# A change to a kernel

A Trainium2 kernel in raw Bass. Each change is traced through the code before it is run; then its result is given, and at the end why.

## The inputs

From the reference program:

~~~python
D_MODEL = 1024
BATCH = 1
SEQ = 256
DEPTH = 1
ATT_Q_HEADS = 8
ATT_KV_HEADS = 2
ATT_HEAD_DIM = 64
WINDOW = 128
ATT_BLOCK = 128
GLA_HEADS = 4
GLA_DK = 64
GLA_DV = 128
GLA_GATE_RANK = 16
GLA_GATE_NORMALIZER = 16.0
GLA_CHUNK = 64
N_EXPERTS = 32
TOP_K = 4
D_EXPERT = 1024
SWIGLU_LIMIT = 7.0
SWIGLU_ALPHA = 1.702
MOE_BLOCK = 128
NORM_EPS = 1e-6
ATT_WIDTH = ATT_Q_HEADS * ATT_HEAD_DIM
ATT_KV_WIDTH = ATT_KV_HEADS * ATT_HEAD_DIM
GLA_K_WIDTH = GLA_HEADS * GLA_DK
GLA_V_WIDTH = GLA_HEADS * GLA_DV
MIX_WIDTH = ATT_WIDTH + GLA_V_WIDTH
IN_SPLITS = (ATT_WIDTH, ATT_KV_WIDTH, ATT_KV_WIDTH, GLA_K_WIDTH, GLA_K_WIDTH, GLA_V_WIDTH, GLA_V_WIDTH, GLA_GATE_RANK)
IN_WIDTH = 2 * ATT_WIDTH + 2 * ATT_KV_WIDTH + 2 * GLA_K_WIDTH + 2 * GLA_V_WIDTH + GLA_GATE_RANK - ATT_WIDTH
HEAD_DIM = 64
D_MIX = D_MODEL
RG_WIDTH = 3 * D_MIX // 8
HG_WIDTH = 3 * D_MIX // 8
SC_WIDTH = D_MIX - RG_WIDTH - HG_WIDTH
RG_HEADS = RG_WIDTH // HEAD_DIM
HG_HEADS = HG_WIDTH // HEAD_DIM
def setup_inputs(seed=0):
    out = dict(first_inputs(seed))
    for name, value in second_inputs(seed + 1).items():
        if name != "x":
            out[name + "_2"] = value
    for name, value in third_inputs(seed + 2).items():
        if name != "x":
            out[name + "_3"] = value
    return out
def setup_inputs(seed=0):
    import zlib
    import numpy as np
    out = dict(_drawn_inputs(seed))
    spreads = {}
    factors = {'rg_b_r_2': 8.0, 'rg_b_i_2': 5.813}
    for name, (base, spread) in spreads.items():
        noise = np.random.default_rng([zlib.crc32(name.encode()), seed]).standard_normal(out[name].shape)
        drawn = base * np.exp(spread * noise) if base else spread * noise
        out[name] = __import__('jax').numpy.asarray(drawn.astype(out[name].dtype))
    for name, factor in factors.items():
        out[name] = (out[name] * factor).astype(out[name].dtype)
    return out
~~~

## The kernel

This version passes the check below. Parts that the changes do not touch are left out, as marked.

~~~python
from contextlib import ExitStack
import numpy as np
import concourse.bass as bass
from concourse import mybir
F32 = mybir.dt.float32
F32R = mybir.dt.float32r
I32 = mybir.dt.int32
ALU = mybir.AluOpType
ACT = mybir.ActivationFunctionType
AX = mybir.AxisListType
MUL, ADD, SUB, MAX, MIN = ALU.mult, ALU.add, ALU.subtract, ALU.max, ALU.min
T = 256
# ... lines 13 to 32 left out
def const_arrays():
# ... lines 34 to 68 left out
    def rope(pos):
        ang = pos.astype(f32)[:, None] * freq
        co, si = np.cos(ang).T.astype(f32), np.sin(ang).T.astype(f32)
# ... lines 72 to 114 left out
class Plan:
    def __init__(self, nc, ctx, A, out):
        self.nc, self.ctx, self.A, self.out = nc, ctx, A, out
        self.counts, self.t, self.n_tiles = {}, {}, 0
        self.V, self.plist = {}, {}
# ... lines 120 to 136 left out
        self.drains, self.held, self.before, self.of = {}, {}, {}, {}
# ... lines 138 to 163 left out
    def mark(self, name, *key):
        self.sem(name)
        self.counts[name].value[key] = self.counts[name].n
    def mm(self, *key):
        return self.at("mm_done", *key)
    def act(self, *key):
        return self.at("act_done", *key)
    def dve(self, *key):
        return self.at("dve_done", *key)
    def pool(self, *key):
        return self.at("pool_done", *key)
# ... lines 175 to 178 left out
    def DVE(self, *key, frees=None):
        return self.up("dve_done", *key, frees=frees)
    def POOL(self, *key):
        return self.up("pool_done", *key)
# ... lines 183 to 204 left out
        src, a, b, _, _ = self.loads[j]
# ... lines 206 to 239 left out
def met(k, e, *name, of=("mm_done", "unit_done", "act_done", "dve_done", "pool_done")):
    for flag in of:
        e.wait_ge(*k.at(flag, "meet", *name))
def meet(k, e, own, *name):
    for flag in own:
        k.mark(flag, "meet", *name)
    met(k, e, *name)
PE_, ACT_, DVE_, POOL_ = ("mm_done", "unit_done"), ("act_done",), ("dve_done",), ("pool_done",)
# ... lines 248 to 264 left out
        src, a, b, _, _ = k.loads[j]
# ... lines 266 to 324 left out
def turn_rows_pe(k, e, nm, src="unit", done=None):
# ... lines 326 to 335 left out
def upper_act(k, e, nm, gain, bias, hi, n=KC, key="hi", frees=False):
    for c in range(n):
        if c % 2 == 0:
            e.wait_ge(*k.mm(nm, "turn", c // 2))
        src = k.got(nm, "turn", c // 2)[:, c % 2 * 256:(c % 2 + 1) * 256]
# ... lines 341 to 343 left out
        elif bias is None:
            e.activation(hi[:, c, :], src, ACT.Copy, scale=gain[:, c:c + 1]).then_inc(*inc)
        else:
            e.activation(hi[:, c, :], src, ACT.Identity, bias=bias[:, c:c + 1], scale=gain[:, c:c + 1]).then_inc(*inc)
def value_dve(k, e, nm, gain, bias, c, *key):
    x, src = k.t["x"][:, c, :], k.got(nm, "turn", c // 2)[:, c % 2 * 256:(c % 2 + 1) * 256]
    inc = k.DVE(*key, frees=(nm, "turn", c // 2))
    if bias is None:
        e.tensor_scalar(x, src, gain[:, c:c + 1], None, MUL).then_inc(*inc)
    else:
        e.tensor_scalar(x, src, gain[:, c:c + 1], bias[:, c:c + 1], MUL, ADD).then_inc(*inc)
def lower_dve(k, e, nm, gain, bias, hi, lo):
    x = k.t["x"]
    for i in range(4):
# ... lines 358 to 361 left out
        for c in (2 * i, 2 * i + 1):
            value_dve(k, e, nm, gain, bias, c)
# ... lines 364 to 366 left out
    e.activation(out, src, ACT.Square, scale=1.0 / 32, accum_out=k.t["quart"][:, 2 * b + h:2 * b + h + 1]).then_inc(*k.ACT(nm, "sq", b, h))
# ... lines 368 to 412 left out
def add_normed_dve(k, e, nm, src, row, frees=None):
# ... lines 414 to 494 left out
        q = 32 * i
        e.matmul(k.bank(e, nm, "wide", i)[:, 0:256], pick[q:q + 32, :], rt[q:q + 32, :]).then_inc(*k.MM(nm, "wide", i))
def to_fm_pe(k, e, nm, tmp, ncol):
    for c in range(ncol):
        bank = k.bank(e, nm, c)
        for b in range(2):
            t = e.transpose(bank[:, b * 128:(b + 1) * 128], tmp[:, b, c * 128:(c + 1) * 128], k.cc("ident"))
        t.then_inc(*k.MM(nm, c))
def to_fm_act(k, e, nm, dst, ncol):
    for c in range(ncol):
        e.wait_ge(*k.mm(nm, c))
        e.activation(dst[:, c, :], k.got(nm, c)[:, 0:256], ACT.Copy).then_inc(*k.ACT(nm, c, frees=(nm, c)))
def to_tok_pe(k, e, nm, src):
    for b in range(2):
        for i in range(2):
            bank = k.bank(e, nm, b, i)
            for c in range(4):
                t = e.transpose(bank[:, c * 128:(c + 1) * 128], src[:, 4 * i + c, b * 128:(b + 1) * 128], k.cc("ident"))
            t.then_inc(*k.MM(nm, b, i))
def to_tok_act(k, e, nm, dst):
    for b in range(2):
        for i in range(2):
            e.wait_ge(*k.mm(nm, b, i))
            e.activation(dst[:, b, i * 512:(i + 1) * 512], k.got(nm, b, i)[:, :], ACT.Copy).then_inc(*k.ACT(nm, b, i, frees=(nm, b, i)))
def silu_dve(k, e, out, z, tmp, scale):
# ... lines 520 to 534 stand in the diff
        t = e.memset(k.t[nm + a], 0.0).then_inc(*k.POOL(nm, a))
def decay_views(k, nm, n, h):
    W = n * 256
    r = 64 if h <= 32 else 2 * h
    v = lambda a: a.rearrange("p (n h) -> p n h", h=2 * h)
    return W // (2 * h), r, v
def decay_dve(k, e, nm, q, kk, g, n, S, between=None):
    W = n * 256
    for r in (64, 128, 256):
        e.tensor_tensor_scan(k.t[f"{nm}P{r}"], k.cc(f"r{r}")[:, 0:W], flat(g), 0.0, MUL, ADD).then_inc(*k.DVE())
    e.wait_ge(*k.dve())
    for li in range(10):
        if li < 8:
            h = LEVELS[li + 1]
            nb, r, v = decay_views(k, nm, n, h)
            P, E = v(k.t[f"{nm}P{r}"]), v(k.t[f"{nm}E{(li + 1) % 2}"])
            e.wait_ge(*k.dve())
            e.tensor_tensor(E, P, P[:, :, h - 1:h].to_broadcast([128, nb, 2 * h]), SUB).then_inc(*k.DVE(nm, "E", li + 1))
        if 0 < li < 9:
            h, i = LEVELS[li], li % 2
            nb, r, v = decay_views(k, nm, n, h)
            E = v(k.t[f"{nm}E{i}"])
            if li >= 2:
                e.wait_ge(*k.mm(nm, "put", li - 2))
            e.wait_ge(*k.pool(nm, f"qe{i}"))
# ... lines 560 to 581 left out
    for li in range(9):
# ... lines 583 to 590 left out
def decay_pe(k, e, nm, q, kk, n, between=None):
    for li, h in enumerate(LEVELS):
# ... lines 593 to 610 left out
        k.mark("mm_done", nm, "put", li)
# ... lines 612 to 620 left out
def param_groups(A):
    one = [("b_ada", 6 * DM)] + [(n, DM) for n in ("g_pre_mix", "g_post_mix", "g_pre_ffn", "g_post_ffn")] \
        + [("b_gla_gate", 256), ("g_gla_norm", 128)]
    second = [(n, int(np.prod(A[n].shape))) for n in (
        "norm_mix_gain_2", "rg_conv_w_2", "rg_conv_b_2", "rg_b_r_2", "rg_b_i_2", "rg_lambda_2",
        "hg_lower_bounds_2", "sc_conv_w_2", "mix_out_gain_2", "norm_ffn_gain_2", "ffn_conv_w_2")]
# ... lines 627 to 631 left out
def lay_params(k, g, names, early, ctx):
# ... lines 633 to 640 left out
    for name, n, r0 in where:
        ap = flat_param(k.A, name)
        k.V[name] = PT[:, r0:r0 + (n + 127) // 128]
# ... lines 644 to 656 left out
    for out, src in k.plist[g][2]:
# ... lines 658 to 666 left out
def params_dve(k, e, g):
# ... lines 668 to 671 left out
    k.mark("dve_done", "params", g)
def start_act(k, e):
    A, t, n = k.A, k.t, 128
# ... lines 675 to 678 left out
def start_pool(k, e):
    A, t, n = k.A, k.t, 128
# ... lines 681 to 687 left out
    e.memset(t["S"].rearrange("p a b c -> p (a b c)"), 0.0).then_inc(*k.POOL("gla", "S"))
# ... lines 689 to 696 left out
    for out, src in ((t["wr"], wview(A["w_router"][0])), (t["b2"], A["b_mlp2"][0])):
# ... lines 698 to 716 left out
def ada_pe(k, e, i):
    bank = k.bank(e, "ada", i)
    for h in range(2):
        u, landed = k.raw_at(("ada", i, h))
        e.wait_ge(*landed)
        for q in range(4):
            c = 4 * h + q
            t = e.matmul(bank[32 * q:32 * q + 32, :], k.t["sc"][:, c:c + 1].to_broadcast([128, 32]), u[:, q, :], start=h == 0, stop=h == 1, skip_group_check=True)
        t.then_inc(*k.MM("ada", i, h))
def flip_pe(k, e, i):
    row = k.t[f"row{i % 2}"]
    if i in ROW_TILES:
        bank = k.bank(e, "gate", i)
# ... lines 730 to 742 left out
def gate_row_act(k, e, i):
    n, j = ROW_TILES[i]
    e.wait_ge(*k.mm("flip", i))
    e.activation(k.t[n][:, j * 512:(j + 1) * 512], k.got("gate", i)[:, :], ACT.Copy).then_inc(*k.ACT("grow", i, frees=("gate", i)))
# ... lines 747 to 781 left out
def first_act(k, e):
    e.wait_ge(*k.mm("c"))
    e.activation(k.t["sc"], k.got("c")[:, 0:KC], ACT.Tanh, scale=0.5).then_inc(*k.ACT("c"))
# ... lines 785 to 789 left out
def first_dve(k, e):
    t = k.t
    e.wait_ge(*k.act("c"))
    silu_dve(k, e, t["sc"], k.got("c")[:, 0:KC], t["sc"], 1.0)
    k.mark("dve_done", "c")
    k.drains[("c",)] = ("dve_done", k.counts["dve_done"].n)
# ... lines 796 to 798 left out
    e.tensor_tensor(t["mod"][:, 0:16], k.mod_bank[:, 0:16], k.V["b_ada"][:, 0:16], ADD).then_inc(*k.DVE())
    e.wait_ge(*k.dve())
    e.scalar_tensor_tensor(t["s1"], t["mod"][:, 8:16], 1.0, k.V["g_pre_mix"], ADD, MUL).then_inc(*k.DVE("mod", 0))
# ... lines 802 to 827 left out
def in_unit_act(k, e, n):
# ... lines 829 to 836 left out
    elif g == 4:
        e.activation(flat(t["gk"]), bank[:, :], ACT.Copy).then_inc(*inc)
    elif g == 9:
        e.activation(t["ga"], bank[0:16, 0:256], ACT.Copy).then_inc(*inc)
    elif g in (5, 6):
# ... lines 842 to 844 left out
    elif g in (7, 8):
# ... lines 846 to 848 left out
    elif g < 2:
# ... lines 850 to 863 left out
        src = bank[64 - half * 64:128 - half * 64, 0:256]
# ... lines 865 to 870 left out
def mixer_pe(k, e):
# ... lines 872 to 877 left out
    bank = k.bank(e, "gla", "gate")
# ... lines 879 to 881 left out
    m.then_inc(*k.MM("gla", "gate"))
# ... lines 883 to 917 left out
def gla_level_pe(k, e, l):
    Q, K_ = k.t[f"glaqe{l % 2}"], k.t[f"glake{l % 2}"]
    e.wait_ge(*k.dve("gla", "level", l))
    for c in range(2):
        banks = [k.bank(e, "gla", "score", l, c, par) for par in range(2)]
        for b in range(1 if l == 2 else 2):
            for par in range(2):
# ... lines 925 to 927 left out
                elif l == 1:
# ... lines 929 to 982 left out
def gla_keep_dve(k, e, l):
# ... lines 984 to 987 left out
    for c in range(2):
        e.wait_ge(*k.mm("gla", "score", l, c))
        for par in range(2):
# ... lines 991 to 995 left out
            elif l == 1:
# ... lines 997 to 1007 left out
def mixer_act(k, e):
# ... lines 1009 to 1018 left out
    e.activation(t["e1"], t["e1"], ACT.Ln, bias=1.0).then_inc(*k.ACT("gla", "ln"))
# ... lines 1020 to 1062 left out
def mixer_dve(k, e):
# ... lines 1064 to 1067 left out
    e.wait_ge(*k.mm("gla", "gate"))
    for j in range(2):
        e.tensor_scalar(t["g"][:, j, :], k.got("gla", "gate")[:, j * 256:(j + 1) * 256], k.V["b_gla_gate"][:, j:j + 1], None, ADD) \
            .then_inc(*(k.DVE("gla", "z", frees=("gla", "gate")) if j else k.DVE()))
# ... lines 1072 to 1100 left out
    for i in range(4):
        e.wait_ge(*k.mm("glan", "wide", i))
        e.scalar_tensor_tensor(t["og"][:, i, :], t["og"][:, i, :], k.V["g_gla_norm"][:, 0:1], k.got("glan", "wide", i)[:, 0:256], MUL, MUL) \
# ... lines 1104 to 1113 left out
    e.tensor_tensor(t["mod"][:, 24:40], k.mod_bank[:, 24:40], k.V["b_ada"][:, 24:40], ADD).then_inc(*k.DVE(frees=("mod",)))
    e.wait_ge(*k.dve())
    e.scalar_tensor_tensor(t["s2"], t["mod"][:, 32:40], 1.0, k.V["g_pre_ffn"], ADD, MUL).then_inc(*k.DVE())
# ... lines 1117 to 1168 left out
def swa_exp_act(k, e, x):
# ... lines 1170 to 1173 left out
    for i in range(2 * w):
        par, a = divmod(i, w)
        inc = k.ACT(frees=("swa", "s", x, par)) if a == w - 1 else k.ACT()
        e.activation(t[f"sap{x % 2}"][:, i * nk:(i + 1) * nk], k.got("swa", "s", x, par)[:, a * nk:(a + 1) * nk], ACT.Exp,
                     bias=t[f"smx{x}"][:, i:i + 1], accum_out=t[f"ssm{x}"][:, i:i + 1]).then_inc(*inc)
# ... lines 1179 to 1187 left out
def swa_diag_pool(k, e, x):
    w = 2 * swa_shape(x)[3]
    e.wait_ge(*k.dve("swa", "r", x))
    e.tensor_tensor(k.t[f"sdg{x}"], over(k.cc("ident"), w), along(k.t[f"ssm{x}"][:, 0:w], 128), MUL).then_inc(*k.POOL("swa", "d", x))
# ... lines 1192 to 1228 left out
    hi, src = swa_places(k, "m_hi", x)
# ... lines 1230 to 1233 left out
    hi, src = swa_places(k, "m_hi", x)
# ... lines 1235 to 1295 left out
def lay_block1(k, ctx):
# ... lines 1297 to 1304 left out
    sb("sc", 128, KC), sb("c", KC, 128), sb("mod", 128, 48)
# ... lines 1306 to 1391 left out
def route_rest_pe(k, e, c):
# ... lines 1393 to 1402 left out
    elif c == 1:
# ... lines 1404 to 1409 left out
    elif c == 3:
# ... lines 1411 to 1593 left out
def gate_dve(k, e, n):
# ... lines 1595 to 1600 left out
    for j in range(UPS[n]):
        bank = k.got("up", n, j)
        e.tensor_scalar(t[f"sx{j}"], bank[:, 0:512:2], 7.0, None, MIN).then_inc(*k.DVE("gate", "x", n, j))
        e.tensor_scalar(a[:, j * 256:(j + 1) * 256], bank[:, 1:512:2], 7.0, -7.0, MIN, MAX).then_inc(*k.DVE(frees=("up", n, j)))
    for j in range(UPS[n]):
        o = a[:, j * 256:(j + 1) * 256]
        e.wait_ge(*k.act("gate", n, j))
        e.scalar_tensor_tensor(t[f"sx{j}"], t[f"sh{j}"], 1.0, t[f"sx{j}"], ADD, MUL).then_inc(*k.DVE("gate", "half", n, j))
        e.wait_ge(*k.dve())
        e.scalar_tensor_tensor(o, o, 1.0, t[f"sx{j}"], ADD, MUL).then_inc(*(k.DVE("gate", n) if j == UPS[n] - 1 else k.DVE()))
def gate_act(k, e, n):
    for j in range(UPS[n]):
        before = [m for m in range(n) if UPS[m] > j]
        if before:
            e.wait_ge(*k.dve("gate", "half", before[-1], j))
        e.wait_ge(*k.dve("gate", "x", n, j))
        e.activation(k.t[f"sh{j}"], k.t[f"sx{j}"], ACT.Tanh, scale=0.851).then_inc(*k.ACT("gate", n, j))
def turn_a_pe(k, e, n):
    bank = k.bank(e, "aT", n)
    e.wait_ge(*k.dve("gate", n))
# ... lines 1621 to 1651 left out
def scatter_pe(k, e, n):
    t = k.t
    e.wait_ge(*k.act("Y", n))
    if SLIM[n]:
# ... lines 1656 to 1660 left out
        k.mark("mm_done", "scatter", n)
# ... lines 1662 to 1666 left out
    k.mark("mm_done", "scatter", n)
def scatter_dve(k, e, n, *key):
    e.wait_ge(*k.dve())
    if SLIM[n]:
        for q in range(4):
# ... lines 1672 to 1674 left out
            if key and q % 2:
                for b in range(2):
                    k.mark("dve_done", *key, b, q // 2)
# ... lines 1678 to 1683 left out
def experts_pe(k, e):
    for p in range(NE + 1):
        if p < NE:
            ups = {n: [k.bank(e, "up", n, j, hold=True) for j in range(UPS[n])] for n in OF[p]}
        for c in range(KC):
# ... lines 1689 to 1695 left out
            elif c == 3 and p >= 2:
                for n in OF[p - 2]:
                    scatter_pe(k, e, n)
            elif c == 4 and p + 1 < NE:
# ... lines 1700 to 1703 left out
            elif c == 6 and p + 1 < NE:
# ... lines 1705 to 1721 left out
    for flag in PE_:
        k.mark(flag, "meet", "experts")
    return past
def experts_act(k, e):
# ... lines 1726 to 1742 left out
    k.mark("act_done", "meet", "experts")
# ... lines 1744 to 1746 left out
def experts_dve(k, e):
# ... lines 1748 to 1766 left out
    k.mark("dve_done", "meet", "experts")
# ... lines 1768 to 1791 left out
def over_count(k, e):
    e.wait_ge(*k.dve("count"))
    return e.value_load(k.t["count"][0:1, 0:1], min_val=0, max_val=T)
def overflow_sp(k, e):
# ... lines 1796 to 1799 left out
    with e.If(e.value_load(t["count"][0:1, 0:1], min_val=0, max_val=T) >= 1):
# ... lines 1801 to 1810 left out
def overflow_pe(k, e, past):
    t, wt, act = k.t, k.wide, k.t["s_act"]
    with e.If(past >= 1):
        met(k, e, "experts")
        for x in range(NE):
            for h in range(4):
                e.wait_ge(*k.at("slow_in", x, "up", h))
                for j in range(2):
# ... lines 1819 to 1821 left out
                    elif x:
# ... lines 1823 to 1828 left out
                k.mark("slow_mm_done", x, "up", h)
            e.wait_ge(*k.at("slow_dve_done", x, 3, 1))
            for hf in range(2):
# ... lines 1832 to 1838 left out
                k.mark("slow_mm_done", x, "down", hf)
# ... lines 1840 to 1942 left out
def normed_dve(k, e, nm, chunks):
    y, gain = k.t["y2"], k.V["mix_out_gain_2"]
    e.wait_ge(*k.dve())
    for i, c in enumerate(chunks):
        e.wait_ge(*k.mm(nm, "wide", i))
        e.scalar_tensor_tensor(y[:, c, :], y[:, c, :], gain[:, c:c + 1], k.got(nm, "wide", i)[:, 0:256], MUL, MUL).then_inc(*k.DVE("y2", c, frees=(nm, "wide", i)))
def mix_upper_act(k, e, i):
    e.wait_ge(*k.dve("y2", 2 * i))
    e.wait_ge(*k.dve("y2", 2 * i + 1))
    e.activation(pair(k.t["a2_hi"], i), pair(k.t["y2"], i), ACT.Copy).then_inc(*k.ACT("y2", "hi", i))
def mix_lower_dve(k, e, i):
    e.wait_ge(*k.act("y2", "hi", i))
    e.tensor_tensor(pair(k.t["a2_lo"], i), pair(k.t["y2"], i), pair(k.t["a2_hi"], i).bitcast(F32), SUB).then_inc(*k.DVE("y2", "lo", i))
def block2_pe(k, e):
# ... lines 1957 to 1961 left out
    e.wait_ge(*k.dve("hg", "in"))
    decay_pe(k, e, "hg", t["hq"], t["hk"], 3, between_pe)
    e.wait_ge(*k.act("headsA", "sq"))
    heads_pe(k, e, "headsA", [t["sq2"][:, c, :] for c in HEADS_A], k.cc("b32"))
    e.wait_ge(*k.act("z", 11))
    e.wait_ge(*k.dve("hg", "score", 8, 2, 1))
    for c in range(3):
        bank = k.bank(e, "hg", "out", c)
        for par in range(2):
            decay_out(k, e, t["hS"], 2 * c + par, lambda b, o=par * 64, c=c: t["z"][:, 12 + c, b * 128 + o:b * 128 + o + 64],
                      bank[par * 64:par * 64 + 64, 0:256], *(("hg", "out", c) if par else ()))
    spread_pe(k, e, "headsA", t["rtA"], k.cc("pick2"))
    e.wait_ge(*k.act("headsB", "sq"))
    heads_pe(k, e, "headsB", [t["sq2"][:, c, :] for c in HEADS_B], k.cc("b32"))
    acc = acc_banks(k, e, "w_out_2")
    for n, i in enumerate(MIX_ORDER):
        if n == 1:
            spread_pe(k, e, "headsB", t["rtB"], k.cc("pick2"))
        if n == 2:
            e.wait_ge(*k.total("p_in"))
            to_fm_pe(k, e, "p2", t["p_tok"], 2)
        e.wait_ge(*k.dve("y2", "lo", i))
        rows_pe(k, e, "w_out_2", acc, k.first["w_out_2"] + n, pair(t["a2_hi"], i), pair(t["a2_lo"], i), n == 0, n == 3)
    acc_free(k, "w_out_2")
    meet(k, e, PE_, "mix2")
def between_pe(k, e, li):
    t = k.t
    if li < 7:
# ... lines 1990 to 1996 stand in the diff
                m = e.matmul(bank[:, i * 256:(i + 1) * 256], t[bd][:, c, :], t["u"][:, c, :])
            m.then_inc(*k.MM("rg", c))
def block2_act(k, e):
    t, f = k.t, k.t["z"][:, 9:12, :]
    rms_act(k, e, "mix2")
    split_act(k, e, k.first["w_in_2"] + 2)
    upper_act(k, e, "mix2", k.V["norm_mix_gain_2"], None, t["a2_hi"])
    e.wait_ge(*k.dve("BD"))
    for n, bd, _, _ in RG:
        src = k.A[n][0].rearrange("(c two) d e -> two d c e", two=2)
        for par in range(2):
            o = par * 64
            e.dma_start(t[bd][o:o + 64, :, o:o + 64], src[par]).then_inc(*k.up("rg_in", by=16))
    e1, e0 = t["rg_sm"][:, 3:6], t["hg_sm"][:, 0:3]
    split_act(k, e, k.first["w_in_2"] + 3)
    e.activation(e1, k.V["rg_lambda_2"], ACT.Abs).then_inc(*k.ACT())
    e.wait_ge(*k.act())
    e.activation(e1, e1, ACT.Exp, scale=-1.0).then_inc(*k.ACT("rg", "e1"))
    e.wait_ge(*k.dve("hg", "e0"))
    e.activation(e0, e0, ACT.Exp).then_inc(*k.ACT("hg", "e0"))
    z_unit_act(k, e, 0)
    z_unit_act(k, e, 1)
    e.wait_ge(*k.act())
    e.activation(f, f, ACT.Exp, scale=-1.0).then_inc(*k.ACT("hg", "f"))
    z_unit_act(k, e, 2)
    e.wait_ge(*k.act())
    e.wait_ge(*k.dve("mix2", "lo", 3))
    e.activation(t["hth"], t["hq"], ACT.Tanh, scale=0.5).then_inc(*k.ACT("hg", "q"))
    e.wait_ge(*k.dve("hg", "k"))
    e.activation(f, f, ACT.Ln).then_inc(*k.ACT("hg", "ln"))
    z_unit_act(k, e, 3)
    z_unit_act(k, e, 4)
    decay_act(k, e, "hg", between_act)
    for c in range(3):
# ... lines 2031 to 2037 stand in the diff
    heads_act(k, e, "headsB", t["rtB"])
    e.dma_start(t["p_tok"], k.A["p_2"][0, 0].rearrange("(b p) n -> p b n", p=128)).then_inc(*k.up("p_in", by=16))
    u = k.first["w_out_2"]
    split_act(k, e, u + 3)
    mix_upper_act(k, e, 1)
    mix_upper_act(k, e, 2)
    split_act(k, e, u + 4)
    for c in range(2):
        e.wait_ge(*k.mm("p2", c))
        e.activation(t["p_hi"][:, c, :], k.got("p2", c)[:, 0:256], ACT.Copy).then_inc(*k.ACT("p2", c))
    for n in (2, 3, 4):
        split_act(k, e, u + n + 3)
    meet(k, e, ACT_, "mix2")
def between_act(k, e, li):
    t, sm = k.t, k.t["rg_sm"]
    if li < 7:
        z_unit_act(k, e, 5 + li)
    if li == 3:
        e.wait_ge(*k.dve("rg", "hb"))
        for c in range(3):
            e.wait_ge(*k.mm("rg", c))
            for i, (n, bd, o, hb) in enumerate(RG):
                e.activation(t[o][:, c, :], k.got("rg", c)[:, i * 256:(i + 1) * 256], ACT.Tanh, bias=sm[:, hb + c:hb + c + 1], scale=0.5) \
                    .then_inc(*k.ACT(*(("rg", o) if c == 2 else ()), frees=("rg", c) if i else None))
    elif li == 4:
        e.wait_ge(*k.dve("rg", "log_a"))
        e.activation(t["a"], t["r"], ACT.Exp).then_inc(*k.ACT("rg", "a"))
        e.wait_ge(*k.act())
        e.activation(t["r"], t["r"], ACT.Tanh).then_inc(*k.ACT("rg", "t"))
    elif li == 5:
        e.wait_ge(*k.dve("rg", "b2"))
        e.activation(t["rb2"], t["rb2"], ACT.Sqrt, scale=-1.0).then_inc(*k.ACT("rg", "beta"))
# ... lines 2070 to 2076 stand in the diff
    elif li == 8:
        heads_act(k, e, "headsA", t["rtA"])
def block2_dve(k, e):
    t, sm, hl, f = k.t, k.t["hg_sm"], k.V["hg_lower_bounds_2"], k.t["z"][:, 9:12, :]
    e0, lb, om = sm[:, 0:3], sm[:, 3:6], sm[:, 6:9]
    rms_dve(k, e, "mix2")
    split_dve(k, e, k.first["w_in_2"] + 1)
    lower_dve(k, e, "mix2", k.V["norm_mix_gain_2"], None, t["a2_hi"], t["a2_lo"])
    e.wait_ge(*k.dve())
    for i in range(2):
        e.memset(t[f"BD{i}"], 0.0).then_inc(*(k.DVE("BD") if i else k.DVE()))
    e.tensor_tensor(e0, hl, hl, SUB).then_inc(*k.DVE("hg", "e0"))
    split_dve(k, e, k.first["w_in_2"] + 3)
    rg_decay_dve(k, e)
    e.wait_ge(*k.act("hg", "e0"))
    e.reciprocal(lb, e0).then_inc(*k.DVE())
    e.wait_ge(*k.dve())
    e.tensor_tensor(e0, e0, lb, MUL).then_inc(*k.DVE())
    e.wait_ge(*k.dve())
    e.tensor_tensor(lb, e0, e0, SUB).then_inc(*k.DVE())
    e.wait_ge(*k.dve())
    e.tensor_scalar(om, lb, -1.0, 1.0, MUL, ADD).then_inc(*k.DVE())
    z_unit_dve(k, e, 1)
    e.wait_ge(*k.act("hg", "f"))
    e.tensor_scalar(f, f, 1.0, None, ADD).then_inc(*k.DVE())
# ... lines 2102 to 2105 left out
    e.tensor_tensor(f, f, along(om, T), MUL).then_inc(*k.DVE())
    e.wait_ge(*k.dve())
    e.tensor_tensor(f, f, along(lb, T), ADD).then_inc(*k.DVE())
    e.wait_ge(*k.dve())
    e.tensor_scalar(t["hk"], f, -1.0, 1.0, MUL, ADD).then_inc(*k.DVE("hg", "k"))
    z_unit_dve(k, e, 3)
    e.wait_ge(*k.act("hg", "q"))
    silu_dve(k, e, t["hq"], t["hq"], t["hth"], 0.125)
    k.mark("dve_done", "hg", "in")
    z_unit_dve(k, e, 4)
    e.wait_ge(*k.act("hg", "ln"))
    e.wait_ge(*k.dve())
    decay_dve(k, e, "hg", t["hq"], t["hk"], f, 3, t["hS"], between_dve)
# ... lines 2119 to 2125 left out
    e.tensor_tensor(t["y2"][:, 3:6, :], t["y2"][:, 3:6, :], t["z"][:, 15:18, :], MUL).then_inc(*k.DVE())
# ... lines 2127 to 2139 left out
def rg_decay_dve(k, e):
    V, sm = k.V, k.t["rg_sm"]
    nlam, e1, zz, z2, acc = [sm[:, 3 * i:3 * i + 3] for i in range(5)]
    sp8 = sm[:, 21:24]
    e.tensor_scalar(sm[:, 15:18], V["rg_b_r_2"], 0.5, None, MUL).then_inc(*k.DVE())
    e.tensor_scalar(sm[:, 18:21], V["rg_b_i_2"], 0.5, None, MUL).then_inc(*k.DVE("rg", "hb"))
    e.wait_ge(*k.act("rg", "e1"))
    e.tensor_scalar(zz, e1, 2.0, None, ADD).then_inc(*k.DVE())
    e.wait_ge(*k.dve())
    e.reciprocal(zz, zz).then_inc(*k.DVE())
    e.wait_ge(*k.dve())
    e.tensor_tensor(zz, zz, e1, MUL).then_inc(*k.DVE())
    e.wait_ge(*k.dve())
    e.tensor_tensor(z2, zz, zz, MUL).then_inc(*k.DVE())
    e.memset(acc, 1.0 / 17).then_inc(*k.DVE())
    for n in range(15, 0, -2):
        e.wait_ge(*k.dve())
        e.tensor_tensor(acc, acc, z2, MUL).then_inc(*k.DVE())
        e.wait_ge(*k.dve())
        e.tensor_scalar(acc, acc, 1.0 / n, None, ADD).then_inc(*k.DVE())
    e.wait_ge(*k.dve())
    e.tensor_tensor(acc, acc, zz, MUL).then_inc(*k.DVE())
    e.tensor_scalar(nlam, V["rg_lambda_2"], -1.0, 0.0, MUL, MAX).then_inc(*k.DVE())
    e.wait_ge(*k.dve())
    e.scalar_tensor_tensor(sp8, acc, 2.0, nlam, MUL, ADD).then_inc(*k.DVE())
    e.wait_ge(*k.dve())
    e.tensor_scalar(sp8, sp8, -8.0, None, MUL).then_inc(*k.DVE())
def between_dve(k, e, li):
# ... lines 2168 to 2180 stand in the diff
        e.wait_ge(*k.dve())
        e.tensor_tensor(t["r"], t["r"], along(t["rg_sm"][:, 21:24], T), MUL).then_inc(*k.DVE("rg", "log_a"))
        e.tensor_tensor(t["ig"], t["ig"], t["u"], MUL).then_inc(*k.DVE())
    elif li == 5:
        e.wait_ge(*k.act("rg", "a"))
        e.tensor_tensor(t["rb2"], t["a"], t["a"], MUL).then_inc(*k.DVE())
# ... lines 2187 to 2201 stand in the diff
        e.wait_ge(*k.dve())
        for c in range(3):
            e.tensor_tensor_scan(t["u"][:, c, :], t["a"][:, c, :], t["ig"][:, c, :], 0.0, MUL, ADD).then_inc(*k.DVE())
# ... lines 2205 to 2214 stand in the diff
        e.wait_ge(*done(b, h))
        e.tensor_tensor(xa, k.got(sums, "acc", b, h)[:, :], xa, ADD).then_inc(*k.DVE(nm, "x", b, h, frees=(sums, "acc", b, h)))
    return add
def conv_ffn_pe(k, e):
    t = k.t
    acc = acc_banks(k, e, "ple_proj")
    e.wait_ge(*k.dve("p_parts", "lo", 1))
    rows_pe(k, e, "ple_proj", acc, k.first["ple_proj"], t["p_hi"], t["p_lo"], True, True)
    acc_free(k, "ple_proj")
    turn_rows_pe(k, e, "ffn2")
    first_units_pe(k, e, [k.bank(e, "cf", 0, half) for half in range(2)], k.cf_up[0][0], ((), ()), "ffn2", t["f2_hi"], t["f2_lo"])
    for i in range(NFF + 1):
        if 0 < i < NFF:
            for half in range(2):
                unit_mm(k, e, k.bank(e, "cf", i, half), k.cf_up[i][half], t["f2_hi"], t["f2_lo"])
        if i == 1:
            acc = acc_banks(k, e, "cf")
        if i:
            s = (i - 1) % 3
            e.wait_ge(*k.dve(("cf", i - 1), "lo", 0))
            rows_pe(k, e, "cf", acc, k.cf_down[i - 1], t[f"f2a_hi{s}"], t[f"f2a_lo{s}"], i == 1, i == NFF)
    acc_free(k, "cf")
    turn_rows_pe(k, e, "ple", "xa", lambda nm, what, b, h: k.dve(nm, "x", b, h))
    acc = acc_banks(k, e, "ple_gate")
    for i in range(4):
# ... lines 2240 to 2244 left out
def conv_ffn_act(k, e):
    t, fw = k.t, k.V["ffn_conv_w_2"]
# ... lines 2247 to 2252 left out
    upper_act(k, e, "ffn2", k.V["norm_ffn_gain_2"], None, t["f2_hi"])
# ... lines 2254 to 2284 left out
    upper_act(k, e, "fin2", k.V["final_norm_gain_2"], None, t["x_hi"])
def conv_ffn_dve(k, e):
    t, fw = k.t, k.V["ffn_conv_w_2"]
    rms_dve(k, e, "ffn2", add_sums_dve(k, e, "ffn2", sums_done(k, "w_out_2"), "w_out_2"))
    split_dve(k, e, k.first["ple_proj"] + 3)
    lower_dve(k, e, "ffn2", k.V["norm_ffn_gain_2"], None, t["f2_hi"], t["f2_lo"])
    for i in range(NFF):
        g, s = t[f"cv{i % 2}"], t[f"cs{i % 2}"]
        for half in range(2):
            split_dve(k, e, k.cf_up[i][half] + 3)
            for j in range(2):
# ... lines 2296 to 2299 left out
                e.scalar_tensor_tensor(o[:, 1:T], z0[:, 0:T - 1], fw[:, 44 + ch:45 + ch], o[:, 1:T], MUL, ADD).then_inc(*k.DVE())
                e.wait_ge(*k.dve())
                e.scalar_tensor_tensor(o[:, 2:T], z0[:, 0:T - 2], fw[:, ch:ch + 1], o[:, 2:T], MUL, ADD).then_inc(*k.DVE(frees=("cf", i, half)))
        k.mark("dve_done", "cf", "conv", i)
# ... lines 2304 to 2328 left out
    lower_dve(k, e, "fin2", k.V["final_norm_gain_2"], None, t["x_hi"], t["x_lo"])
# ... lines 2330 to 2341 left out
def lay_block2(k, ctx):
    A = k.A
    sb = lambda name, *sh: k.sb(name, sh, F32, ctx)
    k.sb("p_hi", [128, 2, 256], F32R, ctx), k.sb("p_lo", [128, 2, 256], F32R, ctx)
    for n, a in (("y2", "unit"), ("sq2", "scrap")):
        k.t[n] = flat(k.t[a]).rearrange("p (c t) -> p c t", c=KC)
    with ExitStack() as c3:
# ... lines 2349 to 2354 left out
        lay_decay(k, "hg", 3, c3)
        k.t["hq"], k.t["rb2"] = z[:, 6:9, :], z[:, 0:3, :]
        k.t["hth"] = k.t["u"] = k.t["sq2"][:, 0:3, :]
        k.t["r"] = k.t["gth"] = k.t["sq2"][:, 3:6, :]
        k.t["rtA"], k.t["rtB"] = z[:, 0, :], z[:, 1, :]
        k.t["p_tok"] = k.t["sq2"][:, 0:2, :]
        for n, a in (("BD0", "y2"), ("BD1", "sq2")):
            k.t[n] = flat(k.t[a][:, 6:8, :])[:, 0:384].rearrange("p (c e) -> p c e", c=3)
        k.t["a"], k.t["ig"] = k.t["y2"][:, 0:3, :], k.t["y2"][:, 3:6, :]
# ... lines 2364 to 2380 left out
def norm_act(k, e, nm, ln):
    t, mv = k.t, k.t["moments"]
    gain, bias = k.V[ln + "_g_3"], k.V[ln + "_b_3"]
# ... lines 2384 to 2389 left out
    for h in range(2):
        cols = slice(h * 512, (h + 1) * 512)
        e.activation(t["unit"][:, 0, cols], t["xa"][:, 0, cols], ACT.Identity, bias=mv[:, 0, 2:3], scale=mv[:, 0, 1:2]).then_inc(*k.ACT(nm, "unit", 0, h))
    std(1)
    upper_act(k, e, nm, gain, bias, t["x_hi"])
# ... lines 2395 to 2413 left out
def norm_dve(k, e, nm, ln, u, scale):
    t, mv = k.t, k.t["moments"]
    gain, bias = k.V[ln + "_g_3"], k.V[ln + "_b_3"]
# ... lines 2417 to 2428 left out
    lower_dve(k, e, nm, gain, bias, t["x_hi"], t["x_lo"])
# ... lines 2430 to 2465 left out
def residual_pool(k, e, nm, prev, ln):
    t = k.t
    e.wait_ge(*k.at("rows_in", ln, "b"))
    e.tensor_scalar(t["rows"], t["rows"], ALPHA, None, MUL).then_inc(*k.POOL())
    e.wait_ge(*k.dve(prev, "lo", 3))
    e.wait_ge(*k.pool())
    for b in range(2):
        e.tensor_tensor(t["xa"][:, b, :], t["unit"][:, b, :], t["rows"][:, 0, :], MUL).then_inc(*k.POOL())
        e.wait_ge(*k.pool())
        e.tensor_tensor(t["xa"][:, b, :], t["xa"][:, b, :], t["rows"][:, 1, :], ADD).then_inc(*(k.POOL(nm, "x") if b else k.POOL()))
def ffn3_pe(k, e, nm, prev):
    t = k.t
    ups, downs = k.ffn3[nm]
    for i in range(NFF + 1):
        if i == 0:
            first_units_pe(k, e, [k.bank(e, nm, 0, half) for half in range(2)], ups[0][0], ((), ()), prev, t["x_hi"], t["x_lo"])
        elif i < NFF:
# ... lines 2483 to 2491 left out
def ffn3_act(k, e, nm, ln):
    ups, downs = k.ffn3[nm]
    for i in range(NFF):
        s = k.t[f"tmp{i % 2}"]
# ... lines 2496 to 2510 left out
def ffn3_dve(k, e, nm):
    ups, downs = k.ffn3[nm]
    for i in range(NFF):
        s = k.t[f"tmp{i % 2}"]
# ... lines 2515 to 2527 left out
def first_residual_pool(k, e):
    t = k.t
    e.wait_ge(*k.at("rows_in", "fin2", "b"))
    e.tensor_scalar(t["rows"][:, 0, :], t["rows"][:, 0, :], ALPHA, None, MUL).then_inc(*k.POOL())
    e.wait_ge(*k.dve("fin2", "lo", 3))
    e.wait_ge(*k.pool())
    for b in range(2):
        e.tensor_tensor(t["xa"][:, b, :], t["unit"][:, b, :], t["rows"][:, 0, :], MUL).then_inc(*(k.POOL("l0_ffn1", "x") if b else k.POOL()))
# ... lines 2536 to 2539 left out
def gmlp_pe(k, e):
    t = k.t
    first_units_pe(k, e, [k.bank(e, "gm_v", g) for g in range(2)], k.first["gm_v"], ((0, 1), (0, 1)), "l0_ffn1", t["x_hi"], t["x_lo"])
    for g in range(2, 12):
# ... lines 2544 to 2551 left out
        elif g == 6:
# ... lines 2553 to 2587 left out
def gmlp_act(k, e):
# ... lines 2589 to 2611 left out
    for i in range(6):
        v = t["gv3"][:, 0, 4 * i:4 * i + 4, :].rearrange("p a c -> p (a c)")
        e.activation(v, v, ACT.Identity, bias=mv[:, 0, 2:3], scale=mv[:, 0, 1:2]).then_inc(*k.ACT("gm", "unit", i))
# ... lines 2615 to 2617 left out
    for i in range(13):
        if i < 12:
# ... lines 2620 to 2622 left out
            parts_act(k, e, ("gm", i), t[f"tmp{i % 2}"], t[f"act_hi{i % 2}"])
# ... lines 2624 to 2629 left out
def gmlp_dve(k, e):
    t = k.t
    v, mv = t["gv3"], t["mv"]
    for g in range(12):
# ... lines 2634 to 2639 left out
        if g == 5:
# ... lines 2641 to 2645 left out
            k.mark("dve_done", "gm", "wT")
# ... lines 2647 to 2660 left out
    def mix(i):
        o, u, bank = t[f"tmp{i % 2}"], t[f"gel{i % 4}"], k.got("gm", "mix", i)
        e.wait_ge(*k.pool("gm", "mbias", 2 * i + 1))
        e.wait_ge(*k.mm("gm", "mix", i))
        for j in range(2):
            ch = 2 * i + j
            e.scalar_tensor_tensor(two(o[:, j, :]), two(bank[:, j * 256:(j + 1) * 256]), k.V["l0_gm_ln_g_3"][:, ch:ch + 1],
# ... lines 2668 to 2681 left out
def gmlp_pool(k, e):
    t = k.t
    e.memset(t["wT"], 0.0).then_inc(*k.POOL("gm", "wT"))
    e.memset(t["gones"], 1.0).then_inc(*k.POOL("gm", "ones"))
# ... lines 2686 to 2688 left out
    for ch in range(24):
        for a, n, g in gm_groups(ch):
            e.wait_ge(*k.pool())
            e.tensor_scalar(t["mbias"][a:a + n, ch, :], t["wsum"][a:a + n, g, :], k.V["l0_gm_ln_b_3"][a:a + n, ch:ch + 1], None, MUL).then_inc(*k.POOL())
            e.wait_ge(*k.pool())
            e.tensor_tensor(t["mbias"][a:a + n, ch, :], t["mbias"][a:a + n, ch, :], t["gbs"][a:a + n, g, :], ADD).then_inc(*k.POOL())
        k.mark("pool_done", "gm", "mbias", ch)
# ... lines 2696 to 2703 left out
def rope_dve(k, e, nm):
    i, t = k.ropes.index(nm), k.t
    raw, tmp = t[f"raw{i % 2}"], t[f"rtmp{i % 2}"]
    e.wait_ge(*k.mm("rope", nm))
    e.tensor_tensor(tmp, two(k.got("rope", nm)[:, :]), over(k.cc("sin"), 2), MUL).then_inc(*k.DVE(frees=("rope", nm)))
    e.tensor_tensor(raw, raw, over(k.cc("cos"), 2), MUL).then_inc(*k.DVE())
    e.wait_ge(*k.dve())
    if nm < 4:
        e.tensor_tensor(t["nq"][:, 2 * nm:2 * nm + 2, :], raw, tmp, ADD).then_inc(*k.DVE("rope", nm))
        return
    d = t["ks" if nm == 6 else "kw"]
    for par in range(2):
        lo = par * 64
        for half in range(2):
            e.tensor_tensor(d[half * 64:half * 64 + 64, par:4:2, :], raw[lo:lo + 64, :, :], tmp[lo:lo + 64, :, :], ADD) \
                .then_inc(*(k.DVE("rope", nm) if par + half == 2 else k.DVE()))
NSA_TOK = (14, 15, 18, 19, 20)
def nsa_in_pe(k, e):
    t = k.t
    first_units_pe(k, e, [k.bank(e, "nsa", g) for g in range(2)], k.first["nsa"], ((), ()), "l1_ffn1", t["x_hi"], t["x_lo"])
    for g in range(2, 11):
# ... lines 2725 to 2734 left out
        elif g == 8:
            compressed_k_pe(k, e)
        elif g == 9:
            turned_k_pe(k, e)
            hidden_pe(k, e, "v")
        elif g == 10:
# ... lines 2741 to 2744 left out
def nsa_in_act(k, e):
    t = k.t
    for g in range(11):
# ... lines 2748 to 2755 left out
        elif g in (7, 9):
# ... lines 2757 to 2764 left out
        elif g == 8:
            compressed_k_act(k, e)
        elif g == 9:
# ... lines 2768 to 2771 left out
def nsa_in_dve(k, e):
    t = k.t
    for g in range(11):
# ... lines 2775 to 2781 left out
        elif g in k.ropes:
            rope_dve(k, e, g)
        elif g == 9:
            compressed_k_dve(k, e)
        elif g == 10:
# ... lines 2787 to 2799 left out
def blocks_dve(k, e, nm):
    t, i = k.t, "kv".index(nm)
    src, blk = t[f"n{nm}c"], t[f"blk{i}"]
# ... lines 2803 to 2811 left out
    e.tensor_tensor(blk, blk, along(k.V[f"l1_nsa_cmp_pe_{nm}_3"], 60), ADD).then_inc(*k.DVE("cmp", "blk", nm))
# ... lines 2813 to 2828 left out
        src = k.got("cmp", "v", h)[:, 0:60].rearrange("p (g n) -> p g n", g=4)
# ... lines 2830 to 2873 left out
def short_dve(k, e, n, step):
# ... lines 2875 to 2888 left out
    gate = t["gt"][:, n, :].rearrange("p (h b) -> p h b", b=3)[:, :, 0]
# ... lines 2890 to 2894 left out
    e.scalar_tensor_tensor(sm, sm, k.cc("any")[:, n:n + 1], gate, MUL, MUL).then_inc(*k.DVE())
# ... lines 2896 to 2915 left out
        for s, src in enumerate(sets):
# ... lines 2917 to 2930 left out
def job_exp_act(k, e, x):
# ... lines 2932 to 2935 left out
    for par in range(2):
        e.wait_ge(*k.dve("att", "max", x, par))
        for a in range(w):
            i = par * w + a
            e.activation(t[f"ap{x % 3}"][:, i * nk:(i + 1) * nk], k.got("att", "s", x, par)[:, a * nk:(a + 1) * nk], ACT.Exp,
                         bias=t[f"amx{x % 4}"][:, i:i + 1], accum_out=t[f"asm{x % 4}"][:, i:i + 1]) \
# ... lines 2942 to 2958 left out
def job_weight_pool(k, e, x):
    e.wait_ge(*k.dve("att", "r", x))
    p, r = job_weighted(k, x, 1)
    e.tensor_tensor(p, p, r, MUL).then_inc(*k.POOL("att", "w", x, 1))
# ... lines 2963 to 2995 left out
        src, b, cc = (0, i % 2, i // 2) if n else (i // 2, 0, i % 2)
# ... lines 2997 to 3074 left out
def lay_block3(k, ctx):
    A = k.A
# ... lines 3077 to 3079 left out
    for i in range(2):
        k.sb(f"tmp{i}", [128, 2, 256], F32, ctx)
# ... lines 3082 to 3092 left out
    A = k.A
# ... lines 3094 to 3113 left out
def lay_nsa(k, c):
    A = k.A
# ... lines 3116 to 3137 left out
    k.nsa_outs = [spare[:, i, :] for i in range(4)] + [flat(k.t[f"tmp{i}"]) for i in range(2)]
# ... lines 3139 to 3182 left out
    last_norm_act(k, e, "l1_ffn2")
def program_dve(k, e):
    start_dve(k, e)
    first_dve(k, e)
    mixer_dve(k, e)
    mixer_out_dve(k, e)
    route_dve(k, e)
    overflow_dve(k, e, experts_dve(k, e))
    moe_out_dve(k, e)
    block2_dve(k, e)
    conv_ffn_dve(k, e)
    last = {nm: downs[-1] for nm, (_, downs) in k.ffn3.items()}
    ffn3_dve(k, e, "l0_ffn1")
    norm_dve(k, e, "l0_ffn1", "l0_ln1", last["l0_ffn1"], 0.5)
    gmlp_dve(k, e)
    ffn3_dve(k, e, "l0_ffn2")
    norm_dve(k, e, "l0_ffn2", "l0_ln3", last["l0_ffn2"], 0.5)
    ffn3_dve(k, e, "l1_ffn1")
    norm_dve(k, e, "l1_ffn1", "l1_ln1", last["l1_ffn1"], 0.5)
    nsa_in_dve(k, e)
    nsa_dve(k, e)
    ffn3_dve(k, e, "l1_ffn2")
    last_norm_dve(k, e, "l1_ffn2", last["l1_ffn2"], 0.5)
def program_pool(k, e):
    start_pool(k, e)
# ... lines 3208 to 3213 stand in the diff
    gmlp_pool(k, e)
    meet(k, e, POOL_, "gm")
    residual_pool(k, e, "l0_ffn2", "gm", "l0_ln2")
    residual_pool(k, e, "l1_ffn1", "l0_ffn2", "l0_ln3")
    residual_pool(k, e, "nsa", "l1_ffn1", "l1_ln1")
    meet(k, e, POOL_, "nsa_in")
    nsa_pool(k, e)
    residual_pool(k, e, "l1_ffn2", "nsa", "l1_ln2")
def program_sp(k, e):
    loads_sp(k, e, 0, k.last_load)
    experts_sp(k, e)
    e.wait_ge(*k.expert_free(max(m for m in range(6 * NE) if 2 * (m % NEXP) < NSLOT)))
    loads_sp(k, e, k.last_load, k.last_load + NSLOT)
    overflow_sp(k, e)
    loads_sp(k, e, k.last_load + NSLOT, len(k.loads))
    out_sp(k, e)
def program(nc, A, out):
    ctx = ExitStack()
    with ctx:
        k = Plan(nc, ctx, A, out)
        lay_start(k)
        with ExitStack() as early:
            lay_early(k, early)
            with ExitStack() as c:
                lay_block1(k, c)
# ... lines 3239 to 3262 left out
def declare(nc, inputs):
    arrays, A = {}, {}
# ... lines 3265 to 3267 left out
        A[name] = nc.dram_tensor("in_" + name, a.shape, mybir.dt.from_np(a.dtype), kind="ExternalInput").ap()
    out = nc.dram_tensor("out_0", (1, T, DM), F32, kind="ExternalOutput").ap()
# ... lines 3270 to 3278 left out
~~~

## The check

Each version is built for the chip and then run in the instruction-level simulator with its race detector on. The run must end, and the outputs must be finite and agree with the reference within bounds. A version can fail by a data race, a semaphore race, a deadlock, NaN or inf, wrong values, a read of memory that it has not written, or a refusal by the build. The simulator fills memory that was never written with NaN and refuses most reads of bytes that still belong to an earlier tile.

## Change 1, to the kernel above

~~~diff
--- before.py
+++ after.py
@@ -520,15 +520,36 @@
     e.scalar_tensor_tensor(tmp, tmp, 1.0, z, ADD, MUL).then_inc(*k.DVE())
     e.wait_ge(*k.dve())
     e.tensor_scalar(out, tmp, 0.5 * scale, None, MUL).then_inc(*k.DVE())
-def conv_dve(k, e, out, src, taps, bias):
+def conv_pool(k, e, out, src, taps, bias):
     n = len(taps)
     if bias is None:
-        e.tensor_scalar(out, src, taps[-1], None, MUL).then_inc(*k.DVE())
+        e.tensor_scalar(out, src, taps[-1], None, MUL).then_inc(*k.POOL())
     else:
-        e.tensor_scalar(out, src, taps[-1], bias, MUL, ADD).then_inc(*k.DVE())
+        e.tensor_scalar(out, src, taps[-1], bias, MUL, ADD).then_inc(*k.POOL())
     for d in range(1, n):
-        e.wait_ge(*k.dve())
-        e.scalar_tensor_tensor(out[:, d:T], src[:, 0:T - d], taps[-1 - d], out[:, d:T], MUL, ADD).then_inc(*k.DVE())
+        e.wait_ge(*k.pool())
+        e.scalar_tensor_tensor(out[:, d:T], src[:, 0:T - d], taps[-1 - d], out[:, d:T], MUL, ADD).then_inc(*k.POOL())
+def block2_pool(k, e):
+    t, V, z, y = k.t, k.V, k.t["z"], k.t["y2"]
+    cw, sw = V["rg_conv_w_2"], V["sc_conv_w_2"]
+    e.wait_ge(*k.dve("hg", "in"))
+    e.wait_ge(*k.act("z", 4))
+    for c in range(3):
+        conv_pool(k, e, t["u"][:, c, :], z[:, c, :], [cw[:, j * 3 + c:j * 3 + c + 1] for j in range(4)], V["rg_conv_b_2"][:, c:c + 1])
+    k.mark("pool_done", "rg", "u")
+    e.wait_ge(*k.act("z", 8))
+    e.tensor_tensor(z[:, 20:22, :], z[:, 20:22, :], z[:, 22:24, :], MUL).then_inc(*k.POOL())
+    e.wait_ge(*k.mm("rg", 2))
+    e.wait_ge(*k.pool())
+    for c in range(2):
+        conv_pool(k, e, y[:, 6 + c, :], z[:, 20 + c, :], [sw[:, j * 2 + c:j * 2 + c + 1] for j in range(3)], None)
+    e.wait_ge(*k.pool())
+    e.tensor_tensor(y[:, 6:8, :], y[:, 6:8, :], z[:, 18:20, :], MUL).then_inc(*k.POOL("sc", "y"))
+    e.wait_ge(*k.act("hg", "g"))
+    gate = z[:, 15:18, :]
+    e.scalar_tensor_tensor(t["gth"], t["gth"], 1.0, gate, ADD, MUL).then_inc(*k.POOL())
+    e.wait_ge(*k.pool())
+    e.tensor_scalar(gate, t["gth"], 0.5, None, MUL).then_inc(*k.POOL("hg", "g"))
 def decay_pool(k, e, nm, S):
     e.memset(S.rearrange("p a b c -> p (a b c)"), 0.0).then_inc(*k.POOL(nm, "S"))
     for a in ("qe0", "qe1", "ke0", "ke1"):
@@ -1990,7 +2011,7 @@
         z_unit_pe(k, e, 5 + li)
     if li == 3:
         e.wait_ge(*k.total("rg_in"))
-        e.wait_ge(*k.dve("rg", "u"))
+        e.wait_ge(*k.pool("rg", "u"))
         for c in range(3):
             bank = k.bank(e, "rg", c)
             for i, (n, bd, o, _) in enumerate(RG):
@@ -2031,7 +2052,7 @@
         e.wait_ge(*k.mm("hg", "out", c))
         e.activation(t["y2"][:, 3 + c, :], k.got("hg", "out", c)[:, 0:256], ACT.Copy).then_inc(*k.ACT(frees=("hg", "out", c)))
     e.wait_ge(*k.act())
-    e.wait_ge(*k.dve("hg", "g"))
+    e.wait_ge(*k.pool("hg", "g"))
     e.activation(t["sq2"][:, 3:6, :], t["y2"][:, 3:6, :], ACT.Square).then_inc(*k.ACT("headsB", "sq"))
     mix_upper_act(k, e, 0)
     mix_upper_act(k, e, 3)
@@ -2070,7 +2091,7 @@
         e.activation(t["z"][:, 3:6, :], t["z"][:, 3:6, :], ACT.Gelu_apprx_tanh).then_inc(*k.ACT("rg", "gelu"))
     elif li == 6:
         e.activation(t["gth"], t["z"][:, 15:18, :], ACT.Tanh, scale=0.5).then_inc(*k.ACT("hg", "g"))
-        e.wait_ge(*k.dve("sc", "y"))
+        e.wait_ge(*k.pool("sc", "y"))
         e.activation(t["sq2"][:, 6:8, :], t["y2"][:, 6:8, :], ACT.Square).then_inc(*k.ACT())
         e.wait_ge(*k.dve("rg", "y"))
         e.activation(t["sq2"][:, 0:3, :], t["y2"][:, 0:3, :], ACT.Square).then_inc(*k.ACT("headsA", "sq"))
@@ -2168,13 +2189,7 @@
     t, V, z, y = k.t, k.V, k.t["z"], k.t["y2"]
     if li < 7:
         z_unit_dve(k, e, 5 + li)
-    if li == 1:
-        e.wait_ge(*k.act("z", 4))
-        cw = V["rg_conv_w_2"]
-        for c in range(3):
-            conv_dve(k, e, t["u"][:, c, :], z[:, c, :], [cw[:, j * 3 + c:j * 3 + c + 1] for j in range(4)], V["rg_conv_b_2"][:, c:c + 1])
-        k.mark("dve_done", "rg", "u")
-    elif li == 4:
+    if li == 4:
         for n, bd, o, _ in RG:
             e.wait_ge(*k.act("rg", o))
             e.tensor_scalar(t[o], t[o], 0.5, 0.5, MUL, ADD).then_inc(*k.DVE())
@@ -2187,15 +2202,6 @@
         e.wait_ge(*k.act("rg", "t"))
         e.wait_ge(*k.dve())
         e.scalar_tensor_tensor(t["rb2"], t["rb2"], 1.0, t["r"], ADD, MUL).then_inc(*k.DVE("rg", "b2"))
-    if li == 5:
-        sw = V["sc_conv_w_2"]
-        e.wait_ge(*k.act("z", 8))
-        e.tensor_tensor(z[:, 20:22, :], z[:, 20:22, :], z[:, 22:24, :], MUL).then_inc(*k.DVE())
-        e.wait_ge(*k.dve())
-        for c in range(2):
-            conv_dve(k, e, y[:, 6 + c, :], z[:, 20 + c, :], [sw[:, j * 2 + c:j * 2 + c + 1] for j in range(3)], None)
-        e.wait_ge(*k.dve())
-        e.tensor_tensor(y[:, 6:8, :], y[:, 6:8, :], z[:, 18:20, :], MUL).then_inc(*k.DVE("sc", "y"))
     elif li == 6:
         e.wait_ge(*k.act("rg", "beta"))
         e.tensor_tensor(t["ig"], t["ig"], t["rb2"], MUL).then_inc(*k.DVE())
@@ -2205,10 +2211,6 @@
         e.wait_ge(*k.act("rg", "gelu"))
         e.wait_ge(*k.dve())
         e.tensor_tensor(y[:, 0:3, :], t["u"], z[:, 3:6, :], MUL).then_inc(*k.DVE("rg", "y"))
-    elif li == 7:
-        e.wait_ge(*k.act("hg", "g"))
-        silu_dve(k, e, z[:, 15:18, :], z[:, 15:18, :], t["gth"], 1.0)
-        k.mark("dve_done", "hg", "g")
 def add_sums_dve(k, e, nm, done, sums):
     def add(b, h):
         xa = quarter(k.t["xa"], b, h)
@@ -3208,6 +3210,7 @@
     for n in ("post1", "experts", "post2"):
         meet(k, e, POOL_, n)
     decay_pool(k, e, "hg", k.t["hS"])
+    block2_pool(k, e)
     for n in ("mix2", "fin2"):
         meet(k, e, POOL_, n)
     first_residual_pool(k, e)
~~~

### Trace

1. The hunks, in the diff's order.
   - `conv_dve` becomes `conv_pool`: same arithmetic, on GpSimd, counted on `pool_done`.
   - New `block2_pool`: the conv of `z[0:3]` into `u` (`sq2[0:3]`); the product and conv of `z[20:24]` into `y2[6:8]`; the SiLU of `z[15:18]` through `gth` (`sq2[3:6]`).
   - PE at li 3 waits `pool("rg","u")`; ACT waits `pool("hg","g")` before the headsB Square and `pool("sc","y")` at li 6.
   - `between_dve` loses its li 1, li 5 (sc) and li 7 blocks.
   - `program_pool` calls `block2_pool` after `decay_pool`, before the `mix2` meet.

2. Branch structure. Before, the chain was `if li == 1 / elif 4 / elif 5`, then `if li == 5 / elif 6 / elif 7`. After, `if li == 4` begins the chain, `elif li == 5` stays, and `elif li == 6` attaches to it. li 4, 5 and 6 each still run exactly one block, and li 7 only skips.

3. Operands on GpSimd. The Trainium skill's PSUM page says GpSimd cannot reach PSUM. `z`, `y2`, `sq2` and the `V` columns are SBUF views (`sq2` and `y2` alias `scrap` and `unit`, the latter also written through ACT and multiplied by Pool in `residual_pool`). `tensor_scalar` with a column scalar and `tensor_tensor` are already issued on Pool (`gm` `mbias`). `scalar_tensor_tensor` on Pool has no other printed use, and the Trainium skill does not say whether it is allowed there. No printed line refuses it, so it remains an uncertainty.

4. First conv, c = 0. `tensor_scalar` writes `u[:,0,:]`, then three taps d = 1, 2, 3 follow, each after `k.pool()`, so every read-modify-write of `out[:, d:T]` waits on the previous completion. The ranges are `out[1:256]` from `src[0:255]`, up to `out[3:256]` from `src[0:253]`. For c = 1 and 2 the output row differs, so no wait is needed at the start. The mark `("rg","u")` takes the count after all 12 instructions, covering every tap.

5. Is `u` free at that time? It aliases `hth`, read as `tmp` by `silu_dve(... t["hth"], 0.125)`. `k.mark("dve_done","hg","in")` follows that SiLU's last instruction, and Pool waits on it. ACT wrote `hth` before DVE's `act("hg","q")` wait, so that write is ordered too. The source rows `z[0:3]` are covered by `act("z", 4)`, the wait the removed block used. The body of `z_unit_dve` is left out, so nothing is claimed about it. The conv weights belong to the second parameter group, whose `rg_lambda_2` DVE reads in `rg_decay_dve` before `hg in`; the loading lines are left out.

6. Who later touches those bytes? PE's `rg` matmuls read `u` after `pool("rg","u")`. DVE at li 4 does `ig *= u` without a Pool wait. It first waits `act("rg", o)`, ACT's tanh waits `mm("rg", c)`, and PE waited on Pool, so the chain closes. `rb2` is `z[0:3]`, which the conv reads; DVE writes it at li 5 after `act("rg","a")`, which lies behind `log_a` and the same chain. The li 6 scan overwrites `u` later still, with PE's reads completed before `mm("rg",2)`.

7. The short conv. `y2[6:8]` is also `BD0`, the stationary operand of the `rg` matmuls. Does Pool overwrite it too early? `e.wait_ge(*k.mm("rg", 2))` stands before the convs, so all three `rg` groups have finished. The product `z[20:22] *= z[22:24]` waits `act("z", 8)` as before, and `k.pool()` follows it ahead of both convs. Each conv runs two taps with waits, and a `k.pool()` precedes the multiply by `z[18:20]`. ACT's Square of `y2[6:8]` waits `pool("sc","y")`; its output `sq2[6:8]` is `BD1`, dead by then through Pool's `mm("rg",2)` wait. DVE's normalisation of chunks 6 and 7 waits on headsA `wide`, which follows that Square.

8. The gate. `gth` aliases `r`. DVE's last read of `r` is the instruction marked `("rg","b2")`; ACT waits for it at li 5 and writes `gth` at li 6. Pool then waits `act("hg","g")`, forms (tanh+1)*gate in `gth`, waits, and writes 0.5 of it into `z[15:18]`. ACT's own tanh read of `z[15:18]` is complete under that wait. The arithmetic equals `silu_dve` with scale 1.0.

9. The gate's readers. ACT waits `pool("hg","g")` before writing `sq2[3:6]`, which closes the reuse of `gth`. DVE multiplies `y2[3:6]` by `z[15:18]` with no Pool wait in the printed line. Is it ordered? That multiply overwrites `y2[3:6]`, which the headsB Square reads, so it must stand behind `act("headsB","sq")` or something later such as the headsB `wide` matmuls. ACT's Pool wait precedes that Square, so the path Pool → ACT → (PE) → DVE covers it. The exact DVE waits lie in left-out lines 2119 to 2125. PE's `out` reads only `z[12:15]`, disjoint from the gate.

10. Deadlock. Pool's waits in order are `hg in` (DVE, before decay), `z 4` (before `decay_act`), `z 8` (first in ACT's li 3), `mm("rg",2)` and `hg g` (ACT's li 6). PE's li 3 runs `z_unit_pe(8)` before it waits for `rg u`, which needs only the first two. ACT issues its gate tanh before it waits for `sc y`, and `sc y` does not need the tanh. The cycle does not form. `decay_pool`'s memsets for `qe0` and the others precede `block2_pool`, so DVE's `pool("hg","qe…")` waits are not held behind it. The `mix2` meet marks Pool's count after the new work.

11. Semaphores. All new increments go to `pool_done` from Pool alone, and no bank `frees` moved. The GpSimd page warns that consecutive Pool instructions are no barrier between cores; here every access stays on its own partitions, and each dependent pair has a `k.pool()` wait anyway.

12. Weighing: no fault follows from the printed lines. The riskiest new access is Pool's overwrite of `BD0` through `y2[6:8]`, closed by `e.wait_ge(*k.mm("rg", 2))`. What remains is whether the builder accepts `scalar_tensor_tensor` on GpSimd, and the unseen waits before the gate multiply. The forecast is a pass.

Verdict before the run: it passes the check (chance of passing: 80 in 100).

### Result

The version was refused by the build.

~~~text
ValueError: I-32207: Engine Pool is invalid for TensorScalarPtr instruction. Must be DVE. A scalar_tensor_tensor runs only on the Vector engine (DVE), and the compiler refuses the program. Use nc.vector.scalar_tensor_tensor
  line 3262, in _: program_pool(k, eng)
  line 3213, in program_pool: block2_pool(k, e)
  line 538, in block2_pool: conv_pool(k, e, t["u"][:, c, :], z[:, c, :], [cw[:, j * 3 + c:j * 3 + c + 1] for j in range(4)], V["rg_conv_b_2"][:, c:c + 1])
  line 531, in conv_pool: e.scalar_tensor_tensor(out[:, d:T], src[:, 0:T - d], taps[-1 - d], out[:, d:T], MUL, ADD).then_inc(*k.POOL())
~~~

## Trying a fix

The build refuses `scalar_tensor_tensor` on Pool: it runs only on DVE. Line 531, the first tap inside `conv_pool`, is reached from line 538, the conv into `u`; lines 3213 and 3262 are the outer callers. Step 3 named this as an open point. Change 1 set it off by moving the tap to Pool unchanged, and the gate's `scalar_tensor_tensor` on `gth` is the same slip, hidden behind the first. The `tensor_scalar` above, with tap and bias columns, was accepted. A repair on Pool has to split each tap into a product in scratch and an add, with a wait between them. `t["r"]` is unused until ACT's tanh behind `mm("rg", c)`; `sq2[6:8]` is dead after `mm("rg", 2)` until ACT's Square behind `pool("sc", "y")`. The gate needs no scratch.

~~~diff
--- before.py
+++ after.py
@@ -521,5 +521,5 @@
     e.wait_ge(*k.dve())
     e.tensor_scalar(out, tmp, 0.5 * scale, None, MUL).then_inc(*k.DVE())
-def conv_pool(k, e, out, src, taps, bias):
+def conv_pool(k, e, out, src, taps, bias, tmp):
     n = len(taps)
     if bias is None:
@@ -529,5 +529,7 @@
     for d in range(1, n):
         e.wait_ge(*k.pool())
-        e.scalar_tensor_tensor(out[:, d:T], src[:, 0:T - d], taps[-1 - d], out[:, d:T], MUL, ADD).then_inc(*k.POOL())
+        e.tensor_scalar(tmp[:, d:T], src[:, 0:T - d], taps[-1 - d], None, MUL).then_inc(*k.POOL())
+        e.wait_ge(*k.pool())
+        e.tensor_tensor(out[:, d:T], out[:, d:T], tmp[:, d:T], ADD).then_inc(*k.POOL())
 def block2_pool(k, e):
     t, V, z, y = k.t, k.V, k.t["z"], k.t["y2"]
@@ -536,5 +538,5 @@
     e.wait_ge(*k.act("z", 4))
     for c in range(3):
-        conv_pool(k, e, t["u"][:, c, :], z[:, c, :], [cw[:, j * 3 + c:j * 3 + c + 1] for j in range(4)], V["rg_conv_b_2"][:, c:c + 1])
+        conv_pool(k, e, t["u"][:, c, :], z[:, c, :], [cw[:, j * 3 + c:j * 3 + c + 1] for j in range(4)], V["rg_conv_b_2"][:, c:c + 1], t["r"][:, c, :])
     k.mark("pool_done", "rg", "u")
     e.wait_ge(*k.act("z", 8))
@@ -543,12 +545,12 @@
     e.wait_ge(*k.pool())
     for c in range(2):
-        conv_pool(k, e, y[:, 6 + c, :], z[:, 20 + c, :], [sw[:, j * 2 + c:j * 2 + c + 1] for j in range(3)], None)
+        conv_pool(k, e, y[:, 6 + c, :], z[:, 20 + c, :], [sw[:, j * 2 + c:j * 2 + c + 1] for j in range(3)], None, t["sq2"][:, 6 + c, :])
     e.wait_ge(*k.pool())
     e.tensor_tensor(y[:, 6:8, :], y[:, 6:8, :], z[:, 18:20, :], MUL).then_inc(*k.POOL("sc", "y"))
     e.wait_ge(*k.act("hg", "g"))
     gate = z[:, 15:18, :]
-    e.scalar_tensor_tensor(t["gth"], t["gth"], 1.0, gate, ADD, MUL).then_inc(*k.POOL())
+    e.tensor_scalar(t["gth"], t["gth"], 1.0, 0.5, ADD, MUL).then_inc(*k.POOL())
     e.wait_ge(*k.pool())
-    e.tensor_scalar(gate, t["gth"], 0.5, None, MUL).then_inc(*k.POOL("hg", "g"))
+    e.tensor_tensor(gate, t["gth"], gate, MUL).then_inc(*k.POOL("hg", "g"))
 def decay_pool(k, e, nm, S):
     e.memset(S.rearrange("p a b c -> p (a b c)"), 0.0).then_inc(*k.POOL(nm, "S"))
~~~

Pool now issues only `tensor_scalar` and `tensor_tensor` here, both used on Pool already, and the arithmetic is kept. No space is added. Every tap waits before its product and before its add, so scratch and output are ordered. The new risk is the scratch: a left-out line could touch `sq2[3:6]` or `sq2[6:8]` in those spans. The printed accesses are all closed by waits, so a pass is likely, though the refusal may still hide another fault. Chance of passing: 86 in 100.

The patched version passed the check.

The run confirms the split taps and the gate; the patched version was not run on a chip. The patch cures the fault for the check and keeps the work on Pool. It gives up fused taps: each becomes two instructions with a wait between them. "`t["r"]` is unused until ACT's tanh" guessed at left-out lines; the run found no conflict there. Neither scratch place was tested alone, and no other printed place needs mending.

## Why change 1 failed

The rule comes from the message: the fused scalar-tensor-tensor opcode belongs to the Vector engine alone, so legality depends on the engine as well as on where the operands lie. Before the change the same opcode stood in `conv_dve` and in the `silu_dve` call for the gate, both run by DVE; that placement protected these lines.

On a chip. The build refuses this version, so no program exists and nothing reaches a chip.

The trace in hindsight. Step 3 went wrong. It raised the deciding question, "`scalar_tensor_tensor` on Pool has no other printed use", then left it with "No printed line refuses it, so it remains an uncertainty", and step 12 forecast a pass over it. The absence of a refusing line was taken as room for legality.

The printed code gave a warning: `gmlp_pool` computes scale-then-add for `mbias` as `e.tensor_scalar(...)`, `e.wait_ge(*k.pool())`, `e.tensor_tensor(... ADD)`, while `normed_dve` and `conv_dve` use `scalar_tensor_tensor` for a scale followed by a second operation with a tensor. That contrast suggests the restriction without proving it.

Step 9 inferred from the hazard, not from a printed wait, that the gate multiply stands behind the Square. The patched version keeps that order and passes the race detector, which bears the inference out. The branch chain of step 2 (except its "still": before the change li 5 ran two blocks), the 12 conv instructions of step 4 and the aliases of steps 5 to 8 recount correctly.

To carry over. When a change moves DVE code to Pool, check each opcode for engine legality, not only its operands' memory; `scalar_tensor_tensor` must stay on DVE, and Pool code that splits a scale and add which one `scalar_tensor_tensor` could do is a warning sign.
